# Reordering the odd projection blocks, spreading the LRU hi/lo split over the sample loop, and starting sample-attention preparation earlier

A Trainium2 kernel in raw Bass, reviewed for correctness before it was run.

## The reference

~~~python
import math
import jax
import jax.numpy as jnp
from jax import lax
import numpy as np
D_MODEL = 1024
BATCH = 1
SEQ = 512
DEPTH = 2
DEC_BATCH = 8
DEC_SEQ = 16
PAST_LEN = 128
CHUNK = 64
Q_BLOCK = 128
N_EVEN = (DEPTH + 1) // 2
N_ODD = DEPTH // 2
D_FF = ((8 * D_MODEL // 3 + 127) // 128) * 128
EPS = 1e-6
NEG_INF = -1e30
LRU_W = D_MODEL // 2
LRU_BLOCKS = 8
LRU_BLOCK = LRU_W // LRU_BLOCKS
LRU_C = 8.0
CONV_W = 4
FOX_HEADS = 8
FOX_DH = (D_MODEL // 2) // FOX_HEADS
FOX_W = FOX_HEADS * FOX_DH
EVEN_MIX_W = LRU_W + FOX_W
EVEN_PROJ = 2 * LRU_W + 3 * FOX_W + FOX_HEADS
DIFF_HEADS = 8
DIFF_DH = D_MODEL // (2 * DIFF_HEADS)
DIFF_W = DIFF_HEADS * 2 * DIFF_DH
ROT_DIM = DIFF_DH // 4
ROPE_THETA = 500000.0
kernel_name = 'streaming_hybrid_rglru_fox_diffattn_step'
def _rmsnorm(x, g):
    xf = x.astype(jnp.float32)
    y = xf * lax.rsqrt(jnp.mean(xf * xf, axis=-1, keepdims=True) + EPS)
    return (y * g.astype(jnp.float32)).astype(x.dtype)
def _swiglu(x, w_in, w_out):
    g, u = jnp.split(x @ w_in, 2, axis=-1)
    return (jax.nn.silu(g) * u) @ w_out
def _rope(x, pos):
    half = ROT_DIM // 2
    inv = ROPE_THETA ** (-jnp.arange(half, dtype=jnp.float32) * (2.0 / ROT_DIM))
    ang = pos.astype(jnp.float32)[:, None] * inv[None, :]
    shape = (ang.shape[0],) + (1,) * (x.ndim - 3) + (half,)
    cos = jnp.cos(ang).reshape(shape).astype(x.dtype)
    sin = jnp.sin(ang).reshape(shape).astype(x.dtype)
    x1 = x[..., :half]
    x2 = x[..., half:ROT_DIM]
    return jnp.concatenate([x1 * cos - x2 * sin, x2 * cos + x1 * sin, x[..., ROT_DIM:]], axis=-1)
def _over_query_blocks(fn, qpos, *qs):
    T = qpos.shape[0]
    if T <= Q_BLOCK:
        return fn(qpos, *qs)
    nb = T // Q_BLOCK
    def split(a):
        return jnp.moveaxis(a.reshape(a.shape[0], nb, Q_BLOCK, *a.shape[2:]), 1, 0)
    out = lax.map(lambda args: fn(args[0], *args[1:]),
                  (qpos.reshape(nb, Q_BLOCK),) + tuple(split(a) for a in qs))
    out = jnp.moveaxis(out, 0, 1)
    return out.reshape(out.shape[0], T, *out.shape[3:])
def _causal_conv(u, buf, w, b):
    T = u.shape[1]
    full = jnp.concatenate([buf.astype(u.dtype), u], axis=1)
    y = b
    for j in range(CONV_W):
        y = y + full[:, j:j + T] * w[j]
    return y, full[:, T:]
def _rglru(u, h0, w_gates, b_gates, lam):
    B, T, C = u.shape
    ub = u.reshape(B, T, LRU_BLOCKS, LRU_BLOCK)
    gates = (jnp.einsum('btnc,ncg->btng', ub, w_gates) + b_gates).astype(jnp.float32)
    r = jax.nn.sigmoid(gates[..., :LRU_BLOCK]).reshape(B, T, C)
    i = jax.nn.sigmoid(gates[..., LRU_BLOCK:]).reshape(B, T, C)
    log_a = -LRU_C * r * jax.nn.softplus(-lam.astype(jnp.float32))
    a = jnp.exp(log_a)
    bx = jnp.sqrt(-jnp.expm1(2.0 * log_a)) * (i * u.astype(jnp.float32))
    bx = bx.at[:, 0].add(a[:, 0] * h0.astype(jnp.float32))
    def combine(left, right):
        a_l, b_l = left
        a_r, b_r = right
        return a_l * a_r, a_r * b_l + b_r
    _, h = lax.associative_scan(combine, (a, bx), axis=1)
    return h, h[:, -1]
def _even_mixer(h, pos, fk_past, fv_past, flogf_past, lru_h0, lru_buf,
                w_in, b_f, conv_w, conv_b, w_gates, b_gates, lam, w_out):
    B, T, _ = h.shape
    cuts = [LRU_W, 2 * LRU_W, 2 * LRU_W + FOX_W, 2 * LRU_W + 2 * FOX_W, 2 * LRU_W + 3 * FOX_W]
    u, gate, q, k, v, f_logit = jnp.split(h @ w_in, cuts, axis=-1)
    uc, new_buf = _causal_conv(u, lru_buf, conv_w, conv_b)
    hs, h_last = _rglru(uc, lru_h0, w_gates, b_gates, lam)
    y_a = hs.astype(h.dtype) * jax.nn.gelu(gate)
    q = q.reshape(B, T, FOX_HEADS, FOX_DH) * (FOX_DH ** -0.5)
    k = k.reshape(B, T, FOX_HEADS, FOX_DH)
    v = v.reshape(B, T, FOX_HEADS, FOX_DH)
    logf = jax.nn.log_sigmoid((f_logit + b_f).astype(jnp.float32))
    P = fk_past.shape[1]
    k_all = jnp.concatenate([fk_past.astype(k.dtype), k], axis=1)
    v_all = jnp.concatenate([fv_past.astype(v.dtype), v], axis=1)
    c_all = jnp.cumsum(jnp.concatenate([flogf_past.astype(jnp.float32), logf], axis=1), axis=1)
    c_keys = c_all.transpose(0, 2, 1)[:, :, None, :]
    c_q = c_all[:, P:]
    kpos = jnp.arange(P + T, dtype=jnp.int32)
    def block(qp, qb, cqb):
        s = jnp.einsum('bqhd,bkhd->bhqk', qb, k_all).astype(jnp.float32)
        s = s + cqb.transpose(0, 2, 1)[..., None] - c_keys
        s = jnp.where(qp[:, None] >= kpos[None, :], s, NEG_INF)
        p = jax.nn.softmax(s, axis=-1).astype(v_all.dtype)
        return jnp.einsum('bhqk,bkhd->bqhd', p, v_all)
    y_b = _over_query_blocks(block, pos, q, c_q).reshape(B, T, FOX_W)
    out = jnp.concatenate([y_a, y_b], axis=-1) @ w_out
    return out, (k, v, logf.astype(h.dtype), h_last.astype(h.dtype), new_buf)
def _diff_mixer(h, pos, dk_past, dv_past, w_in, lam_params, subln_g, w_out, lam_init):
    B, T, _ = h.shape
    q, k, v = jnp.split(h @ w_in, 3, axis=-1)
    q = _rope(q.reshape(B, T, DIFF_HEADS, 2, DIFF_DH), pos) * (DIFF_DH ** -0.5)
    k = _rope(k.reshape(B, T, DIFF_HEADS, 2, DIFF_DH), pos)
    v = v.reshape(B, T, DIFF_HEADS, 2 * DIFF_DH)
    P = dk_past.shape[1]
    k_all = jnp.concatenate([dk_past.astype(k.dtype).reshape(B, P, DIFF_HEADS, 2, DIFF_DH), k], axis=1)
    v_all = jnp.concatenate([dv_past.astype(v.dtype), v], axis=1)
    lp = lam_params.astype(jnp.float32)
    lam = jnp.exp(jnp.sum(lp[0] * lp[1])) - jnp.exp(jnp.sum(lp[2] * lp[3])) + lam_init
    kchunk = jnp.arange(P + T, dtype=jnp.int32) // CHUNK
    def block(qp, qb):
        s = jnp.einsum('bqhcd,bkhcd->bhcqk', qb, k_all).astype(jnp.float32)
        s = jnp.where((qp // CHUNK)[:, None] >= kchunk[None, :], s, NEG_INF)
        p = jax.nn.softmax(s, axis=-1)
        a = (p[:, :, 0] - lam * p[:, :, 1]).astype(v_all.dtype)
        return jnp.einsum('bhqk,bkhd->bqhd', a, v_all)
    o = _over_query_blocks(block, pos, q)
    o = _rmsnorm(o, subln_g) * (1.0 - lam_init)
    out = o.reshape(B, T, DIFF_W) @ w_out
    return out, (k.reshape(B, T, DIFF_HEADS, 2 * DIFF_DH), v)
def _trunk(x, pos, fox_k, fox_v, fox_logf, lru_h, lru_conv, diff_k, diff_v,
           norm_g, w_ffn_in, w_ffn_out, w_in_even, b_fox_f, lru_conv_w, lru_conv_b,
           lru_w_gates, lru_b_gates, lru_lambda, w_out_even, w_in_odd, diff_lambda,
           diff_subln_g, w_out_odd):
    new_even, new_odd = [], []
    for l in range(DEPTH):
        g = norm_g[l]
        x = x + 0.5 * _rmsnorm(_swiglu(_rmsnorm(x, g[0]), w_ffn_in[l, 0], w_ffn_out[l, 0]), g[1])
        hn = _rmsnorm(x, g[2])
        if l % 2 == 0:
            e = l // 2
            m, st = _even_mixer(hn, pos, fox_k[e], fox_v[e], fox_logf[e], lru_h[e], lru_conv[e],
                                w_in_even[e], b_fox_f[e], lru_conv_w[e], lru_conv_b[e],
                                lru_w_gates[e], lru_b_gates[e], lru_lambda[e], w_out_even[e])
            new_even.append(st)
        else:
            o = l // 2
            lam_init = 0.8 - 0.6 * math.exp(-0.3 * l)
            m, st = _diff_mixer(hn, pos, diff_k[o], diff_v[o], w_in_odd[o], diff_lambda[o],
                                diff_subln_g[o], w_out_odd[o], lam_init)
            new_odd.append(st)
        x = x + _rmsnorm(m, g[3])
        x = x + 0.5 * _rmsnorm(_swiglu(_rmsnorm(x, g[4]), w_ffn_in[l, 1], w_ffn_out[l, 1]), g[5])
    even = [jnp.stack(z) for z in zip(*new_even)]
    odd = [jnp.stack(z) for z in zip(*new_odd)]
    return x, even, odd
def setup_inputs(seed: int = 0) -> dict:
    key = jax.random.key(seed)
    ks = jax.random.split(key, 24)
    nrm = jax.random.normal
    f32 = jnp.float32
    u = jax.random.uniform(ks[18], (N_EVEN, LRU_W), f32, 0.9, 0.999)
    s = u ** (1.0 / LRU_C)
    return {
        'x_prompt': nrm(ks[0], (BATCH, SEQ, D_MODEL), f32),
        'x_sample': nrm(ks[1], (DEC_BATCH, DEC_SEQ, D_MODEL), f32),
        'cache_fox_k': nrm(ks[2], (N_EVEN, DEC_BATCH, PAST_LEN, FOX_HEADS, FOX_DH), f32),
        'cache_fox_v': nrm(ks[3], (N_EVEN, DEC_BATCH, PAST_LEN, FOX_HEADS, FOX_DH), f32),
        'cache_fox_logf': jax.nn.log_sigmoid(2.0 + 0.5 * nrm(ks[4], (N_EVEN, DEC_BATCH, PAST_LEN, FOX_HEADS), f32)),
        'state_lru_h': 0.5 * nrm(ks[5], (N_EVEN, DEC_BATCH, LRU_W), f32),
        'state_lru_conv': nrm(ks[6], (N_EVEN, DEC_BATCH, CONV_W - 1, LRU_W), f32),
        'cache_diff_k': nrm(ks[7], (N_ODD, DEC_BATCH, PAST_LEN, DIFF_HEADS, 2 * DIFF_DH), f32),
        'cache_diff_v': nrm(ks[8], (N_ODD, DEC_BATCH, PAST_LEN, DIFF_HEADS, 2 * DIFF_DH), f32),
        'norm_g': 1.0 + 0.05 * nrm(ks[9], (DEPTH, 6, D_MODEL), f32),
        'w_ffn_in': nrm(ks[10], (DEPTH, 2, D_MODEL, 2 * D_FF), f32) * D_MODEL ** -0.5,
        'w_ffn_out': nrm(ks[11], (DEPTH, 2, D_FF, D_MODEL), f32) * D_FF ** -0.5,
        'w_in_even': nrm(ks[12], (N_EVEN, D_MODEL, EVEN_PROJ), f32) * D_MODEL ** -0.5,
        'b_fox_f': 2.0 + 0.5 * nrm(ks[13], (N_EVEN, FOX_HEADS), f32),
        'lru_conv_w': nrm(ks[14], (N_EVEN, CONV_W, LRU_W), f32) * CONV_W ** -0.5,
        'lru_conv_b': 0.01 * nrm(ks[15], (N_EVEN, LRU_W), f32),
        'lru_w_gates': nrm(ks[16], (N_EVEN, LRU_BLOCKS, LRU_BLOCK, 2 * LRU_BLOCK), f32) * LRU_BLOCK ** -0.5,
        'lru_b_gates': 0.01 * nrm(ks[17], (N_EVEN, LRU_BLOCKS, 2 * LRU_BLOCK), f32),
        'lru_lambda': jnp.log(s) - jnp.log1p(-s),
        'w_out_even': nrm(ks[19], (N_EVEN, EVEN_MIX_W, D_MODEL), f32) * EVEN_MIX_W ** -0.5,
        'w_in_odd': nrm(ks[20], (N_ODD, D_MODEL, 3 * DIFF_W), f32) * D_MODEL ** -0.5,
        'diff_lambda': 0.1 * nrm(ks[21], (N_ODD, 4, DIFF_DH), f32),
        'diff_subln_g': 1.0 + 0.05 * nrm(ks[22], (N_ODD, 2 * DIFF_DH), f32),
        'w_out_odd': nrm(ks[23], (N_ODD, DIFF_W, D_MODEL), f32) * DIFF_W ** -0.5,
    }
def reference(x_prompt, x_sample, cache_fox_k, cache_fox_v, cache_fox_logf, state_lru_h,
              state_lru_conv, cache_diff_k, cache_diff_v, norm_g, w_ffn_in, w_ffn_out,
              w_in_even, b_fox_f, lru_conv_w, lru_conv_b, lru_w_gates, lru_b_gates,
              lru_lambda, w_out_even, w_in_odd, diff_lambda, diff_subln_g, w_out_odd):
    weights = (norm_g, w_ffn_in, w_ffn_out, w_in_even, b_fox_f, lru_conv_w, lru_conv_b,
               lru_w_gates, lru_b_gates, lru_lambda, w_out_even, w_in_odd, diff_lambda,
               diff_subln_g, w_out_odd)
    B, S, _ = x_prompt.shape
    dt = x_prompt.dtype
    y_prompt, pe, po = _trunk(
        x_prompt, jnp.arange(S, dtype=jnp.int32),
        jnp.zeros((N_EVEN, B, 0, FOX_HEADS, FOX_DH), dt),
        jnp.zeros((N_EVEN, B, 0, FOX_HEADS, FOX_DH), dt),
        jnp.zeros((N_EVEN, B, 0, FOX_HEADS), dt),
        jnp.zeros((N_EVEN, B, LRU_W), dt),
        jnp.zeros((N_EVEN, B, CONV_W - 1, LRU_W), dt),
        jnp.zeros((N_ODD, B, 0, DIFF_HEADS, 2 * DIFF_DH), dt),
        jnp.zeros((N_ODD, B, 0, DIFF_HEADS, 2 * DIFF_DH), dt),
        *weights)
    past = cache_fox_k.shape[2]
    T = x_sample.shape[1]
    y_sample, se, so = _trunk(
        x_sample, past + jnp.arange(T, dtype=jnp.int32),
        cache_fox_k, cache_fox_v, cache_fox_logf, state_lru_h, state_lru_conv,
        cache_diff_k, cache_diff_v, *weights)
    p_fox_k, p_fox_v, p_fox_logf, p_lru_h, p_lru_conv = pe
    p_diff_k, p_diff_v = po
    s_fox_k, s_fox_v, s_fox_logf, s_lru_h, s_lru_conv = se
    s_diff_k, s_diff_v = so
    return (y_prompt, y_sample,
            p_fox_k, p_fox_v, p_fox_logf, p_lru_h, p_lru_conv, p_diff_k, p_diff_v,
            s_fox_k, s_fox_v, s_fox_logf, s_lru_h, s_lru_conv, s_diff_k, s_diff_v)
_drawn_inputs = setup_inputs
def setup_inputs(seed=0):
    import zlib
    import numpy as np
    out = dict(_drawn_inputs(seed))
    spreads = {}
    factors = {'lru_b_gates': 8.0}
    for name, (base, spread) in spreads.items():
        noise = np.random.default_rng([zlib.crc32(name.encode()), seed]).standard_normal(out[name].shape)
        drawn = base * np.exp(spread * noise) if base else spread * noise
        out[name] = jnp.asarray(drawn.astype(out[name].dtype))
    for name, factor in factors.items():
        out[name] = (out[name] * factor).astype(out[name].dtype)
    return out
~~~

## The kernel before

This version passed the check below.

Parts that the change does not touch are left out, as marked.

~~~python
from contextlib import ExitStack
import concourse.bass as bass
from concourse import mybir
F32 = mybir.dt.float32
F32R = mybir.dt.float32r
ACT = mybir.ActivationFunctionType
ALU = mybir.AluOpType
AX = mybir.AxisListType
P = 128
EPS = 1e-6
D = 1024
KD = D // P
SEQ = 512
NS, TS = 8, 16
PAST = 128
TOK = SEQ + NS * TS
NT = TOK // P
NP = SEQ // P
FF = 2816
KF = FF // P
HALVES = [(0, 256), (256, 384)]
LW = 512
CL = LW // P
NH = 8
DH = 64
CW = 4
UP = CW - 1 + SEQ
US = CW - 1 + TS
UW = UP + NS * US
CHUNK = 64
NEG = -1e30
LAM_INIT = 0.8 - 0.6 * 2.718281828459045 ** -0.3
BW = 512
SLOT = BW + TOK
C_ID, C_UT, C_ONE, C_SL, C_NT, C_NC, C_UB = (i * P for i in (0, 1, 2, 5, 6, 7, 8))
C_COS = 9 * P
C_SIN = C_COS + NT * 8
C_NS = C_SIN + NT * 8
C_ALL = C_NS + TS
R_BUF, R_H0, R_CW, R_CB, R_LAM, R_BR, R_BI = 0, 24, 32, 36, 37, 38, 39
R_ALL = 40
UNITS = {}
# ... lines 43 to 48 left out
RESULT = [(UNITS[_n], KD if _n[1] == "O" else KF) for _n in ("B0", "EO", "B1", "B2", "OO", "B3")]
CHUNKS = {"A0": 0, "EG": KF, "A1": KF + CL, "A2": 2 * KF + CL, "A3": 3 * KF + CL}
XT = {"pre0": 0, "pre1": 5, "yE": 10, "pre2": 15, "pre3": 20, "pre4": 25, "yO": 30, "pre5": 35}
READY = {"pre0": 0, "pre1": 5, "pre2": 10, "pre3": 15, "pre4": 20, "yO": 25, "pre5": 30}
GAIN_PRE = [(0, 0), (0, 2), (0, 4), (1, 0), (1, 2), (1, 4)]
GAIN_POST = [(0, 1), (0, 3), (0, 5), (1, 1), (1, 3), (1, 5)]
STEP = [0.5, 1.0, 0.5, 0.5, 1.0, 0.5]
def build_trunk(nc, a, o):
    ctx = ExitStack()
    with ctx:
        def sb(name, shape, dt=F32):
            return ctx.enter_context(nc.sbuf_tensor(name, shape, dt))
        def sem(name):
            return ctx.enter_context(nc.semaphore(name))
# ... lines 63 to 76 left out
        ps = ctx.enter_context(nc.psum_tensor("ps", [P, 8, 512], F32))
# ... lines 78 to 206 left out
        def sp_unit(sp, u, it, src):
            if it is not None or u >= 4:
                sp.wait_ge(lo_done, (u - 3) + 4 * it if it is not None else u - 3)
            dst = raw[:, u % 4, 0:src.shape[-1]] if len(src.shape) == 2 else \
                raw[:, u % 4, :].rearrange("p (k n) -> p k n", n=P)
            sp.dma_start(dst, src).then_inc(raw_in[u % 4], 16)
        def sp_pairs(sp, name, w, stride, pairs):
# ... lines 214 to 225 left out
            with sp.Fori(1, pairs // 2, 1) as it:
                some(0, it)
        def sp_rows(sp, u0, w, blocks, rows):
            for b, c0 in enumerate(blocks):
                wb = w[:, c0:c0 + BW].rearrange("(k p) n -> p k n", p=P)
# ... lines 231 to 242 left out
        def sp_caches(sp, odd):
            w = (1 + odd) * 512
            kc, vc = (a["cache_diff_k"], a["cache_diff_v"]) if odd else (a["cache_fox_k"], a["cache_fox_v"])
            def keys(s):
                if s >= 2:
                    sp.wait_ge(kt_mm, NS * odd + s - 1)
                if odd:
                    for m in range(2):
                        sp.dma_start(raw[:, s % 2, m * BW:(m + 1) * BW].rearrange("p (h d) -> p h d", d=DH),
                                     kc[0, s][:, :, m * DH:(m + 1) * DH]).then_inc(kc_in[s % 2], 16)
                else:
                    sp.dma_start(raw[:, s % 2, 0:w], kc[0, s].rearrange("t h d -> t (h d)")).then_inc(kc_in[s % 2], 16)
# ... lines 255 to 267 left out
        def _(sp):
            for t in range(NT):
                src = a["x_prompt"][0, t * P:(t + 1) * P, :] if t < NP else \
                    a["x_sample"].rearrange("s t d -> (s t) d")
                sp.dma_start(x[:, t, :], src).then_inc(x_in[t], 16)
            sp_ffn(sp, 0)
            sp_pairs(sp, "EG", a["w_in_even"][0], LW, CL)
            sp_rows(sp, UNITS["ET"], a["w_in_even"][0], [3 * LW, 2 * LW, 4 * LW], KD)
            sp_caches(sp, 0)
            sp_rows(sp, UNITS["EO"], a["w_out_even"][0], [0, BW], KD)
            sp_ffn(sp, 1)
            sp_ffn(sp, 2)
            sp_rows(sp, UNITS["OT"], a["w_in_odd"][0], [D, D + BW, 2 * D, 2 * D + BW, 0, BW], KD)
            sp_caches(sp, 1)
            sp_rows(sp, UNITS["OO"], a["w_out_odd"][0], [0, BW], KD)
            sp_ffn(sp, 3)
            for t in range(NT):
                sp.wait_ge(x_done, 5 * 5 + t + 1)
                dst = o["y_prompt"][0, t * P:(t + 1) * P, :] if t < NP else \
                    o["y_sample"].rearrange("s t d -> (s t) d")
                sp.dma_start(dst, x[:, t, :]).then_inc(out_sem, 16)
            sp.wait_ge(out_sem, 16 * NT)
        def act_hi(act, u, it, n):
            act.wait_ge(raw_in[u % 4], 16 * (u // 4 + 1) + (0 if it is None else 16 * it))
            if it is not None or u >= 2:
                act.wait_ge(used, u - 1 if it is None else (u - 1) + 4 * it)
            return nc.scalar.activation(w_hi[:, u % 2, 0:n], raw[:, u % 4, 0:n], ACT.Copy)
        def dve_lo(dve, u, it, n):
            dve.wait_ge(hi_done, u + 1 if it is None else (u + 1) + 4 * it)
# ... lines 297 to 301 left out
        def act_hi_b(act, u, it, k):
            act_hi(act, u, it, BW)
            nc.scalar.activation(w_hi[:, u % 2, BW:SLOT], at_chunk(k, it), ACT.Copy).then_inc(hi_done, 1)
        def dve_lo_b(dve, u, it, k):
            dve_lo(dve, u, it, BW)
            nc.vector.tensor_tensor(w_lo[:, u % 2, BW:SLOT], at_chunk(k, it),
                                    w_hi[:, u % 2, BW:SLOT].bitcast(F32), ALU.subtract).then_inc(lo_done, 1)
        def reg(base, it, per):
            return base if it is None else base + it * per
# ... lines 311 to 315 left out
        FFN_A = ["A0", "A1", "A2", "A3"]
# ... lines 317 to 397 left out
        def pe_pairs(pe, name, p, chunks, meanwhile=None):
# ... lines 399 to 432 left out
            with pe.Fori(1, chunks // 2, 1) as it:
                chunk(0, it)
                chunk(1, it)
        def pe_row_unit(pe, u, it, k, lhs, banks, start, stop, before=None, done=None):
            pe.wait_ge(lo_done, reg(u + 1, it, 2))
            wh, wl = w_hi[:, u % 2, 0:BW], w_lo[:, u % 2, 0:BW]
# ... lines 439 to 488 left out
        def act_result(act, p, n, tiles=range(NT)):
            for t in tiles:
                if t < NT - 1:
                    act.wait_ge(m_mm, 4 * (2 * p + n) + t + 1)
                else:
                    act.wait_ge(used, RESULT[p][0] + RESULT[p][1] * (n + 1))
                nc.scalar.activation(tok[:, t, n * BW:(n + 1) * BW], bank(out_bank(n, t)), ACT.Copy).then_inc(m_out, 1)
        last_square = []
        def act_norm(act, p, nxt=None):
# ... lines 498 to 578 left out
        def act_xt(act, name, j, t, c0=0):
            i = XT[name] + j
            act.wait_ge(xt_ps, i + 1)
            if name == "yO":
                act.wait_ge(subg_done, 1)
                nc.scalar.activation(xT_hi[:, :, t * P:(t + 1) * P], xt_src(j, 0), ACT.Copy, scale=sub_g).then_inc(xt_hi, 1)
            else:
                nc.scalar.activation(xT_hi[:, c0:KD, t * P:(t + 1) * P], xt_src(j, c0), ACT.Copy).then_inc(xt_hi, 1)
        def dve_xt(dve, name, j, t, c0=0):
            i = XT[name] + j
# ... lines 589 to 591 left out
            if name == "yO":
                dve.wait_ge(subg_done, 1)
                nc.vector.scalar_tensor_tensor(lo, xt_src(j, 0), sub_g, hi, ALU.mult, ALU.subtract).then_inc(xt_lo, 1)
            else:
                nc.vector.tensor_tensor(lo, xt_src(j, c0), hi, ALU.subtract).then_inc(xt_lo, 1)
        def pool_gain_post(pool, p):
            if p:
# ... lines 599 to 617 left out
        def pe_blocks(pe, name, first, blocks, t0, start=None, between=None):
            def one(b, it):
                def free(t):
                    if start and it is None and b == 0:
                        start(t)
                    elif t0 or b or it is not None:
                        pe.wait_ge(t_out, reg(t0 + 5 * (b - 1) + t + 1, it, 5))
                for k in range(KD):
                    u = UNITS[name] + (first + b) * KD + k
# ... lines 627 to 644 left out
            elif blocks > 1:
                with pe.Fori(1, blocks, 1) as it:
                    one(0, it)
        def act_blocks(act, name, dests, t0, scales, before):
            for b in range(len(dests)):
                for k in range(2, KD + (2 if b + 1 < len(dests) else 0)):
# ... lines 651 to 653 left out
        def act_block_out(act, name, b, dest, t0, scale):
            for t in range(NT):
                if t < NT - 1:
                    act.wait_ge(t_mm, 4 * (t0 // 5 + b) + t + 1)
                else:
                    act.wait_ge(used, UNITS[name] + (b + 1) * KD)
                nc.scalar.activation(dest(t), bank(t), ACT.Copy, scale=scale).then_inc(t_out, 1)
        def dve_units(dve, u0, count):
            with dve.Fori(0, count // 4, 1) as it:
                for j in range(4):
# ... lines 664 to 672 left out
        def pe_tr_odd(pe, i0):
            for t in range(NT):
                if t == NP:
                    pe.wait_ge(pairs_done, i0 // 10)
                for j in range(2):
                    pe_tr(pe, i0 + 2 * t + j, (scratch if t == NP else tok[:, t, :])[:, j * BW:(j + 1) * BW])
        def dve_pairs(dve, k):
            dve.wait_ge(rope_done, k + 1)
            nc.vector.tensor_copy(scratch[:, :].rearrange("p (m h d) -> p m h d", m=2, d=DH),
                                  tok[:, NP, :].rearrange("p (h m d) -> p m h d", m=2, d=DH)).then_inc(pairs_done, 1)
        def dve_tr(dve, i, dst):
            dve.wait_ge(tr_mm, i + 1)
            nc.vector.tensor_copy(dst, bank(5 + i % 2).rearrange("p (c n) -> p c n", n=P)).then_inc(tr_out, 1)
        def pe_mix_out(pe, name, p, y):
            for n in range(2):
                banks = [out_bank(n, t) for t in range(NT)]
                def free(t):
                    if n == 0 and t == 0:
                        pe.wait_ge(xt_lo, XT[y] + NT)
                        if y == "yE":
                            pe.wait_ge(lru_end, 1)
                    if n == 1 and banks[t] < 5:
                        pe.wait_ge(m_out, 10 * p + banks[t] + 1)
                for k in range(KD - 2 * n):
                    u = UNITS[name] + n * KD + k
                    pe_row_unit(pe, u, None, k, xt_lhs, banks, k == 0, k == KD - 1,
                                before=free if k == 0 else None, done=m_mm if k == KD - 1 else None)
            pe_last_units(pe, UNITS[name] + 2 * KD - 2, KD - 2, xt_lhs, banks)
        def act_mix_out(act, name, p):
            u0 = UNITS[name]
            for i in range(KD + 2):
                act_hi(act, u0 + i, None, BW).then_inc(hi_done, 1)
            act_result(act, p, 0)
            for i in range(KD + 2, 2 * KD):
                act_hi(act, u0 + i, None, BW).then_inc(hi_done, 1)
        def kv(odd):
            return (kTO, vO, KD) if odd else (kTE, vE, CL)
        def s_banks(s):
            return 2 + 3 * (s % 2)
        def pe_sample(pe, odd):
# ... lines 713 to 741 left out
            def turn(s):
                g = NS * odd + s
                pe.wait_ge(sa_done, g + 1)
                if g:
                    pe.wait_ge(sat_done, g)
                nc.tensor.transpose(bank(7, P), sa[:, 0:P], ident).then_inc(sat_mm, 1)
                if s == NS - 1:
                    nc.tensor.transpose(bank(6, P), sa[:, P:2 * P], ident).then_inc(pn_mm, 1)
            def output(s):
                g = NS * odd + s
                pe.wait_ge(sat_done, g + 1)
                pe.wait_ge(vc_in[s % 2], 16 * (NS // 2 * odd + s // 2 + 1))
                if g:
                    pe.wait_ge(so_done, g)
                for c in range(n):
                    mm = nc.tensor.matmul(bank(4, w, c * w), raw[:, 2 + s % 2, c * P:(c + 1) * P],
                                          sat[:, c * w:(c + 1) * w], start=True, stop=True)
                mm.then_inc(so_mm, 1)
            pe.wait_ge(t_out, 15 + 30 * odd)
            pe.wait_ge(tr_out, 10 + 20 * odd)
            if not odd:
                pe.wait_ge(cq_done, 1)
            keys(0)
            for s in range(NS + 1):
                if s < NS:
                    scores(s)
                if s:
                    turn(s - 1)
                if s + 1 < NS:
                    keys(s + 1)
                if s:
                    output(s - 1)
            pe.wait_ge(pn_done, odd + 1)
            wn = NH // n * P
            for c in range(n):
                mm = nc.tensor.matmul(psf[:, 2 * 512 + c * wn:2 * 512 + (c + 1) * wn], v[:, NP, c * P:(c + 1) * P],
# ... lines 778 to 780 left out
            for c in range(n):
                mm = nc.tensor.transpose(psf[:, 5 * 512 + c * P:5 * 512 + (c + 1) * P], view(scratch, c * P, P), ident)
            mm.then_inc(sot_mm, 1)
        def act_sample(act, odd):
            kT, v, n = kv(odd)
            sp_, sat = s_sp[odd], s_sat[odd]
            def keys(s):
                g = NS * odd + s
                act.wait_ge(kt_mm, g + 1)
                if s >= 2:
                    act.wait_ge(ssc_mm, g - 1)
                if s == 0:
                    act.wait_ge(rope_done if odd else lru_end, 2 if odd else 1)
                nc.scalar.activation(kts[s % 2][:, 0:n, 0:PAST], psf[:, 0:n * P].rearrange("p (c t) -> p c t", t=PAST),
                                     ACT.Copy).then_inc(kt_done, 1)
            def exps(s):
                g = NS * odd + s
                act.wait_ge(smax_done, g + 1)
                if g:
                    act.wait_ge(sa_done, g)
                for m in range(1 + odd):
                    e = nc.scalar.activation(sp_[:, m, :], bank(s_banks(s) + m, PAST + TS), ACT.Exp,
                                             bias=rneg[:, m, s % 2:s % 2 + 1], accum_out=rsum[:, m, s % 2:s % 2 + 1])
                e.then_inc(sp_done, 1)
            def turn(s):
                g = NS * odd + s
                act.wait_ge(sat_mm, g + 1)
                if g:
                    act.wait_ge(so_mm, g)
                nc.scalar.activation(sat, bank(7, P), ACT.Copy).then_inc(sat_done, 1)
            keys(0)
            for s in range(NS + 1):
                if s:
                    turn(s - 1)
                if s < NS:
                    exps(s)
                if s + 1 < NS:
                    keys(s + 1)
        def dve_sample(dve, odd):
            kT, v, n = kv(odd)
            qT = qTO if odd else qTE
            sp_, sa = s_sp[odd], s_sa[odd]
            m = 1 + odd
            ot = view(scratch, 0, n, P)
            if not odd:
                dve.wait_ge(lf_in, 16)
                link(dve, nc.vector.tensor_scalar(nlb.rearrange("p (h q) -> p h q", q=TS),
                                                  lgf[:, NP, :].unsqueeze(2).to_broadcast([P, NH, TS]),
                                                  -1.0, None, ALU.mult))
            if not odd:
                for i in range(2):
                    nc.vector.memset(kts[i][:, CL, :], 0.0)
                    nc.vector.memset(kts[i][:, CL + 1, PAST:], 0.0)
                    nc.vector.tensor_copy(kts[i][:, CL + 1, 0:PAST], con[:, C_SL:C_SL + PAST])
            link(dve, nc.vector.memset(qbd, 0.0) if odd else nc.vector.memset(qbd[:, 0:CL * P + P], 0.0))
            def fill(s):
                g, q0 = NS * odd + s, SEQ + TS * s
                if g:
                    dve.wait_ge(ssc_mm, g)
                if odd:
                    for c in range(4):
                        j, m = c % 2, c // 2
                        nc.vector.tensor_copy(
                            qbd[64 * j:64 * j + 64, BW * m:BW * m + CL * (P + 2 * TS)]
                            .rearrange("p (i x) -> p i x", i=CL)[:, :, TS * j:TS * (j + 1)],
                            qT[64 * j:64 * j + 64, CL * m:CL * (m + 1), q0:q0 + TS])
                else:
                    for j in range(2):
                        nc.vector.tensor_copy(
                            qbd[64 * j:64 * j + 64, TS * j:TS * j + CL * (P + 2 * TS)]
                            .rearrange("p (c x) -> p c x", x=P + 2 * TS)[:, :, 0:TS],
                            qT[64 * j:64 * j + 64, :, q0:q0 + TS])
                    nc.vector.tensor_tensor(prod.rearrange("p (h q) -> p h q", q=TS),
                                            lgf[:, NP, :].unsqueeze(2).to_broadcast([P, NH, TS]),
# ... lines 855 to 858 left out
                    nc.vector.tensor_copy(kts[s % 2][:, CL, PAST:], con[:, C_UB + TS * s:C_UB + TS * (s + 1)])
                nc.vector.tensor_copy(kts[s % 2][:, 0:n, PAST:PAST + TS], kT[:, :, q0:q0 + TS]).then_inc(qb_done, 1)
            def softmax(s):
                g, b, j = NS * odd + s, s_banks(s), s % 2
# ... lines 863 to 885 left out
            def out(s):
                dve.wait_ge(so_mm, NS * odd + s + 1)
                if odd:
                    nc.vector.tensor_copy(ot[:, :, TS * s:TS * (s + 1)],
                                          bank(4, P).rearrange("p (h q) -> p h q", q=TS)).then_inc(so_done, 1)
                else:
                    for j in range(2):
                        oc = nc.vector.tensor_copy(ot[64 * j:64 * j + 64, :, TS * s:TS * (s + 1)],
                                                   ps[64 * j:64 * j + 64, 4, 0:P]
                                                   .rearrange("p (c x) -> p c x", x=2 * TS)[:, :, TS * j:TS * (j + 1)])
                    oc.then_inc(so_done, 1)
            fill(0)
            for s in range(NS):
                softmax(s)
                if s + 1 < NS:
                    fill(s + 1)
                if s:
                    out(s - 1)
                normalize(s)
            dve.wait_ge(pn_mm, odd + 1)
            mine = con[:, C_UB:C_UB + P].rearrange("p (s q) -> p s q", q=TS)[:, :, TS - 1]
            nc.vector.tensor_tensor(pn_b, bank(6, P).rearrange("p (h q) -> p h q", q=TS).unsqueeze(2).to_broadcast([P, NH, NS, TS]),
                                    mine.unsqueeze(1).unsqueeze(3).to_broadcast([P, NH, NS, TS]), ALU.mult).then_inc(pn_done, 1)
            out(NS - 1)
            dve.wait_ge(so_done, NS * (odd + 1))
            dve.wait_ge(sn_mm, odd + 1)
            if odd:
                nc.vector.tensor_tensor(ot, ot, psf[:, 2 * 512:2 * 512 + D].rearrange("p (h x) -> p h x", x=P),
                                        ALU.add).then_inc(sn_done, 1)
            else:
                for j in range(2):
                    rows = slice(64 * j, 64 * j + 64)
                    oc = nc.vector.tensor_tensor(ot[rows], ot[rows], psf[rows, 2 * 512:2 * 512 + D]
                                                 .rearrange("p (c e x) -> p c e x", c=CL, e=2)[:, :, j, :], ALU.add)
                oc.then_inc(sn_done, 1)
# ... lines 921 to 929 left out
        NSTEP = NP * NH
        BEHIND = (3, 2)
# ... lines 932 to 993 left out
        def act_prompt(act, odd):
# ... lines 995 to 997 left out
            for j in range(NSTEP + d):
                if j < NSTEP:
# ... lines 1000 to 1002 left out
                    if not odd and i == 0:
# ... lines 1004 to 1006 left out
                        elif h == 0:
                            act.wait_ge(sot_done, 1)
                        nc.scalar.activation(negc[:, h % 2, :], bank(6), ACT.Copy).then_inc(nc_done, 1)
                    act.wait_ge(s_ready, g + 1)
                    r = slice(n % 4, n % 4 + 1)
# ... lines 1012 to 1023 left out
                if j >= d:
# ... lines 1025 to 1031 left out
                    nc.scalar.activation(pt, bank((4 if odd else 2) + n % 2, w).rearrange("p (k n) -> p k n", n=P),
                                         ACT.Copy).then_inc(pt_done, 1)
        def dve_prompt(dve, odd):
            st = steps(odd)
# ... lines 1036 to 1071 left out
            def out(n, i, h):
                g = g0 + n
                dve.wait_ge(pv_mm, g + 1)
                if odd:
                    nc.vector.tensor_copy(tok[:, i, h * P:(h + 1) * P], bank(6 + n % 2, P)).then_inc(o_done, 1)
                else:
                    dve.wait_ge(c_done, g + 1)
# ... lines 1079 to 1111 left out
        def dve_even_pairs(dve):
# ... lines 1113 to 1117 left out
            for c in range(CL):
# ... lines 1119 to 1128 left out
                for half in range(2):
                    at0, w = HALVES[half]
                    half_ready(dve, u0, c0, c, None, 1, half)
                    nc.vector.tensor_copy(gate[:, c, at0:at0 + w], bank(4 * (c % 2) + 2 + half, w)).then_inc(h_done, 1)
                dve_lo(dve, u0 + 2 * c + 3, None, n).then_inc(lo_done, 1)
                dve.wait_ge(h_done, 2 * (c0 + c + 1))
# ... lines 1135 to 1155 left out
        def act_forget(act):
            act.wait_ge(f_mm, 1)
            for half, (at0, w) in enumerate(HALVES):
                nc.scalar.activation(f_rows[:, at0:at0 + w], ps[0:2 * NH, 5 + half, 0:w], ACT.Copy).then_inc(f_out, 1)
        def pe_forget_turn(pe):
            pe.wait_ge(f_out, 2)
# ... lines 1162 to 1195 left out
        LRU_AT = [(4, 5, 6), (7, 10, 11), (12, 13, 14), (15, 18, 19)]
        K_AT, Q_AT = 20, 22
# ... lines 1198 to 1232 left out
        def pe_between(pe, m):
# ... lines 1234 to 1240 left out
            if m == K_AT:
                pe.wait_ge(i_done, CL)
                pe_cumulate(pe)
                pe.wait_ge(t_out, 5)
                for t in range(NT):
                    pe_tr(pe, t, tok[:, t, LW:D])
            if m == Q_AT:
                pe.wait_ge(t_out, 10)
                for t in range(NT):
                    pe_tr(pe, NT + t, tok[:, t, 0:LW])
        def act_lru(act, c, step):
            if step == 0:
                act.wait_ge(gate_mm, c + 1)
                if c:
                    act.wait_ge(ya_done, c)
                nc.scalar.activation(r_c, psf[:, 5 * 512:5 * 512 + TOK], ACT.Sigmoid,
                                     bias=par[:, c, R_BR:R_BR + 1]).then_inc(r_done, 1)
# ... lines 1258 to 1269 left out
        def act_even_blocks(act):
            act_forget(act)
            dests = [(lambda t: tok[:, t, LW:D], 1.0), (lambda t: tok[:, t, 0:LW], DH ** -0.5),
                     (lambda t: vE[:, t, :], 1.0)]
            for m in range(3, 3 * KD):
                act_hi(act, UNITS["ET"] + m, None, BW).then_inc(hi_done, 1)
                if m == 3:
                    act.wait_ge(e_abs, 1)
                    nc.scalar.activation(lst2, lst1, ACT.Exp, scale=-1.0).then_inc(e_exp, 1)
                if m % KD == 1 and m > KD:
                    b = m // KD - 1
                    act_block_out(act, "ET", b, dests[b][0], 0, dests[b][1])
                for c in range(CL):
                    for step in range(3):
                        if LRU_AT[c][step] == m:
                            act_lru(act, c, step)
            act_block_out(act, "ET", 2, dests[2][0], 0, dests[2][1])
            act.wait_ge(ya_done, CL)
            nc.scalar.activation(xT_hi[:, 0:CL, :], gate, ACT.Copy).then_inc(ya_hi, 1)
        def dve_even_blocks(dve):
            link(dve, nc.vector.memset(hl, 0.0))
            for m in range(3, 3 * KD):
                dve_lo(dve, UNITS["ET"] + m, None, BW).then_inc(lo_done, 1)
                if m == 3:
                    dve_forget(dve)
                for c in range(CL):
                    for step in range(3):
                        if LRU_AT[c][step] == m:
                            dve_lru(dve, c, step)
                if m == K_AT + 2:
                    dve.wait_ge(cq_mm, 1)
                    nc.vector.tensor_copy(cq, bank(7, NP * NH, 64).rearrange("p (t h) -> p t h", h=NH)).then_inc(cq_done, 1)
                    dve.wait_ge(ya_done, CL)
                    for t in range(NT):
                        dve_tr(dve, t, tile_of(kTE, t))
            for t in range(NT):
                dve_tr(dve, NT + t, tile_of(qTE, t))
            dve.wait_ge(ya_hi, 1)
            nc.vector.tensor_tensor(xT_lo[:, 0:CL, :], gate, xT_hi[:, 0:CL, :].bitcast(F32),
                                    ALU.subtract).then_inc(lru_end, 1)
        def dve_lru(dve, c, step):
            g_c = gelu_g[:, c, :]
            if step == 0:
                dve.wait_ge(i_done, c + 1)
                dve.wait_ge(conv_done, c + 1)
                link(dve, nc.vector.tensor_tensor(i_c, i_c, conv_u[:, c, :], ALU.mult))
                dve.wait_ge(gs_done, c + 1)
                link(dve, nc.vector.tensor_tensor(g_c, g_c, gate[:, c, :], ALU.mult))
            elif step == 1:
                dve.wait_ge(t_done, c + 1)
                d_c = conv_u[:, c, :]
                link(dve, nc.vector.tensor_scalar(d_c, t_c, 1.0, None, ALU.add))
# ... lines 1322 to 1330 left out
            else:
# ... lines 1332 to 1337 left out
                nc.vector.tensor_copy(hl[:, c, 1:9].unsqueeze(2), samples(t_c)[:, :, TS - 1:TS]).then_inc(hl_ready, 1)
                nc.vector.tensor_tensor(gate[:, c, :], t_c, g_c, ALU.mult).then_inc(ya_done, 1)
        def pe_last_rows(pe):
            pe.wait_ge(hl_ready, CL)
# ... lines 1342 to 1344 left out
        def rope(dve, k):
# ... lines 1346 to 1353 left out
            nc.vector.tensor_tensor(x1, rot[0], rot[1], ALU.subtract)
            nc.vector.tensor_tensor(x2, rot[2], rot[3], ALU.add).then_inc(rope_done, 1)
        def tile_of(t, n):
            return t[:, :, n * P:(n + 1) * P]
        A, E, O = (lambda f: (UNITS["A%d" % f], D)), (UNITS["EG"], D), (UNITS["OT"], BW)
        @block.scalar
        def _(act):
# ... lines 1361 to 1364 left out
            nc.scalar.activation(lamc[:, 2:4], lamc[:, 0:2], ACT.Exp).then_inc(lam_exp, 1)
            nc.scalar.activation(wf[:, :, 0:NH], wf_raw, ACT.Copy).then_inc(wf_hi_done, 1)
            act_ffn(act, 0, 0)
            act_norm(act, 0, E)
# ... lines 1369 to 1371 left out
            act.wait_ge(hl_ps, 1)
            nc.scalar.activation(hl_rows[0:64, :], ps[0:64, 7, :], ACT.Copy).then_inc(hl_copied, 1)
            act_prompt(act, 0)
            for t in range(NT):
                act_xt(act, "yE", t, t, CL)
            act_mix_out(act, "EO", 1)
            act_norm(act, 1, A(1))
            act_ffn(act, 1, 2)
            act_norm(act, 2, A(2))
            act_ffn(act, 2, 3)
            act_norm(act, 3, O)
            def before(b):
                if b == 4:
                    act.wait_ge(tr_mm, 20)
                    act.wait_ge(k_out, 64)
            act_blocks(act, "OT", [lambda t: tok[:, t, 0:BW], lambda t: tok[:, t, BW:D],
                                   lambda t: vO[:, t, 0:BW], lambda t: vO[:, t, BW:D],
                                   lambda t: tok[:, t, 0:BW], lambda t: tok[:, t, BW:D]],
                       15, [1.0] * 4 + [DH ** -0.5] * 2, before)
            act_sample(act, 1)
            act_prompt(act, 1)
            for j in range(NT):
                act_xt(act, "yO", j, (j + NP) % NT)
            act_mix_out(act, "OO", 4)
            act_norm(act, 4, A(3))
            act_ffn(act, 3, 5)
            act_norm(act, 5)
        @block.vector
        def _(dve):
            for t in range(NT):
                dve.wait_ge(x_in[t], 16)
# ... lines 1403 to 1410 left out
            dve.wait_ge(wf_hi_done, 1)
            nc.vector.tensor_tensor(wf[:, :, NH:], wf_raw, wf[:, :, 0:NH].bitcast(F32), ALU.subtract).then_inc(wf_lo_done, 1)
            dve.wait_ge(par_ps, 1)
            nc.vector.tensor_copy(par[:, :, :], bank(7, CL * R_ALL).rearrange("p (c r) -> p c r", r=R_ALL)).then_inc(par_done, 1)
# ... lines 1415 to 1420 left out
            for t in range(NT):
                dve_xt(dve, "yE", t, t, CL)
            dve_units(dve, UNITS["EO"], 2 * KD)
            dve_norm(dve, 1, A(1))
            dve_ffn(dve, 1)
            dve_norm(dve, 2, A(2))
            dve_ffn(dve, 2)
            dve_norm(dve, 3, O)
            u = UNITS["OT"]
            dve_units(dve, u + 2, 2 * KD)
            dve.wait_ge(t_out, 15 + 10)
            rope(dve, 0)
            dve_pairs(dve, 0)
            dve_units(dve, u + 2 + 2 * KD, KD)
            for t in range(NT):
                for j in range(2):
                    dve_tr(dve, 10 + 2 * t + j, tile_of(kTO, t)[:, 4 * j:4 * j + 4, :])
            dve_units(dve, u + 2 + 3 * KD, 3 * KD - 2)
            dve.wait_ge(t_out, 15 + 30)
            rope(dve, 1)
            dve_pairs(dve, 1)
            for t in range(NT):
                for j in range(2):
                    dve_tr(dve, 20 + 2 * t + j, tile_of(qTO, t)[:, 4 * j:4 * j + 4, :])
            dve_sample(dve, 1)
            dve_prompt(dve, 1)
            for j in range(NT):
                dve_xt(dve, "yO", j, (j + NP) % NT)
            dve_units(dve, UNITS["OO"], 2 * KD)
            dve_norm(dve, 4, A(3))
            dve_ffn(dve, 3)
            dve_norm(dve, 5)
        @block.tensor
        def _(pe):
# ... lines 1455 to 1464 left out
            pe_blocks(pe, "ET", 0, 3, 0,
                      lambda t: pe.wait_ge(h_done, 2 * (CHUNKS["EG"] + CL) - (0 if t == 4 else 2)),
                      lambda m: pe_between(pe, m))
            pe_sample(pe, 0)
# ... lines 1469 to 1478 left out
            pe_norm(pe, 4)
            pe_blocks(pe, "OT", 0, 3, 15, lambda t: pe.wait_ge(xt_lo, XT["pre4"] + NT))
            pe.wait_ge(rope_done, 1)
            pe_tr_odd(pe, 10)
            pe_blocks(pe, "OT", 3, 3, 30)
            pe.wait_ge(rope_done, 2)
            pe_tr_odd(pe, 20)
            pe_sample(pe, 1)
# ... lines 1487 to 1495 left out
        def _(pool):
# ... lines 1497 to 1505 left out
            pool.dma_start(prow[R_BR:R_BI + 1, :].rearrange("j (n g) -> j n g", g=DH),
                           a["lru_b_gates"][0].rearrange("n (j g) -> j n g", g=DH)).then_inc(par_in, 16)
            pool.dma_start(wf_raw, a["w_in_even"][0].rearrange("(k p) n -> p k n", p=P)[:, :, 2 * LW + 3 * LW:])\
                .then_inc(par_in, 16)
# ... lines 1510 to 1528 left out
            def store(name, tile, done):
                pool.dma_start(o["p_" + name][0, 0].rearrange("(t p) h d -> p t (h d)", p=P), tile[:, 0:NP, :])\
                    .then_inc(done, 16)
                pool.dma_start(o["s_" + name][0].rearrange("s t h d -> (s t) (h d)"), tile[:, NP, :]).then_inc(done, 16)
            pool.wait_ge(t_out, 5)
            store("fox_k", tok[:, :, LW:D], k_out)
            pool.wait_ge(t_out, 15)
            store("fox_v", vE, v_out)
            pool.wait_ge(logf_done, 1)
# ... lines 1538 to 1543 left out
                pool.dma_start(dst.rearrange(form) if form else dst, hl_rows[r:r + n, :]).then_inc(out_sem2, 16)
            pool.wait_ge(out_sem2, 16 * 6)
            pool_norm(pool, 1)
            pool_gain_post(pool, 2)
            pool_gain_pre(pool, 3)
            pool_norm(pool, 2)
            pool_gain_post(pool, 3)
            pool_gain_pre(pool, 4)
            pool_norm(pool, 3)
            pool.dma_start(sub_g, a["diff_subln_g"][0].unsqueeze(1)).then_inc(subg_in, 16)
            pool.wait_ge(rope_done, 1)
            store("diff_k", tok, k_out)
            pool.wait_ge(t_out, 15 + 20)
            store("diff_v", vO, v_out)
            for k in range(NT):
                pool.wait_ge(sq_done, k + 1)
                nc.gpsimd.tensor_scalar(s_ss, s_ss, 1.0 / P, EPS, ALU.mult, ALU.add).then_inc(gs, 1)
                pool_count[0] += 1
                pool.wait_ge(gs, pool_count[0])
                nc.gpsimd.tensor_tensor(s_rs, s_ss, nhalf.to_broadcast([P, NH]), ALU.pow).then_inc(srs_done, 1)
            pool_gain_post(pool, 4)
            pool_gain_pre(pool, 5)
            pool_norm(pool, 4)
            pool_gain_post(pool, 5)
            pool_norm(pool, 5)
_INS = ['x_prompt', 'x_sample', 'cache_fox_k', 'cache_fox_v', 'cache_fox_logf', 'state_lru_h', 'state_lru_conv',
        'cache_diff_k', 'cache_diff_v', 'norm_g', 'w_ffn_in', 'w_ffn_out', 'w_in_even', 'b_fox_f', 'lru_conv_w',
        'lru_conv_b', 'lru_w_gates', 'lru_b_gates', 'lru_lambda', 'w_out_even', 'w_in_odd', 'diff_lambda',
        'diff_subln_g', 'w_out_odd']
def _group(prefix, b, t):
# ... lines 1574 to 1577 left out
_OUTS = [('y_prompt', (1, SEQ, D)), ('y_sample', (NS, TS, D))] + _group('p_', 1, SEQ) + _group('s_', NS, TS)
def _constants():
# ... lines 1580 to 1589 left out
    pos = np.concatenate([np.arange(SEQ), PAST + np.tile(np.arange(TS), NS)]).astype(np.float32).reshape(NT, P).T
# ... lines 1591 to 1596 left out
def kernel(**inputs):
# ... lines 1598 to 1602 left out
    for name, v in [(n, inputs[n]) for n in _INS] + [("consts", _constants())]:
        v = _np.ascontiguousarray(v)
        arrays["in_" + name] = v
        ins[name] = nc.dram_tensor("in_" + name, v.shape, F32, kind="ExternalInput").ap()
    for name, shape in _OUTS:
        outs[name] = nc.dram_tensor("out_" + name, shape, F32, kind="ExternalOutput").ap()
# ... lines 1609 to 1612 left out
~~~

## The change

The change shortens the serial stretch between the projection blocks and sample attention. In the odd layer the second value block moves behind both query blocks, so rotary embedding of the queries on the Vector engine overlaps the last block's matmuls. In the even layer the hi/lo split of the LRU output is cut into four chunk-sized pieces inside the first four sample iterations. Constant and zero fills for the sample phase move to a separate function called earlier, and the first key transposes start once only their own PSUM banks are drained.

~~~diff
--- before.py
+++ after.py
@@ -276,9 +276,9 @@
             sp_caches(sp, 0)
             sp_rows(sp, UNITS["EO"], a["w_out_even"][0], [0, BW], KD)
             sp_ffn(sp, 1)
             sp_ffn(sp, 2)
-            sp_rows(sp, UNITS["OT"], a["w_in_odd"][0], [D, D + BW, 2 * D, 2 * D + BW, 0, BW], KD)
+            sp_rows(sp, UNITS["OT"], a["w_in_odd"][0], [D, D + BW, 2 * D, 0, BW, 2 * D + BW], KD)
             sp_caches(sp, 1)
             sp_rows(sp, UNITS["OO"], a["w_out_odd"][0], [0, BW], KD)
             sp_ffn(sp, 3)
             for t in range(NT):
@@ -689,9 +689,9 @@
                 def free(t):
                     if n == 0 and t == 0:
                         pe.wait_ge(xt_lo, XT[y] + NT)
                         if y == "yE":
-                            pe.wait_ge(lru_end, 1)
+                            pe.wait_ge(lru_end, CL)
                     if n == 1 and banks[t] < 5:
                         pe.wait_ge(m_out, 10 * p + banks[t] + 1)
                 for k in range(KD - 2 * n):
                     u = UNITS[name] + n * KD + k
@@ -756,13 +756,14 @@
                 for c in range(n):
                     mm = nc.tensor.matmul(bank(4, w, c * w), raw[:, 2 + s % 2, c * P:(c + 1) * P],
                                           sat[:, c * w:(c + 1) * w], start=True, stop=True)
                 mm.then_inc(so_mm, 1)
-            pe.wait_ge(t_out, 15 + 30 * odd)
+            pe.wait_ge(t_out, 12 + 30 * odd)
             pe.wait_ge(tr_out, 10 + 20 * odd)
             if not odd:
                 pe.wait_ge(cq_done, 1)
             keys(0)
+            pe.wait_ge(t_out, 15 + 30 * odd)
             for s in range(NS + 1):
                 if s < NS:
                     scores(s)
                 if s:
@@ -789,9 +790,9 @@
                 act.wait_ge(kt_mm, g + 1)
                 if s >= 2:
                     act.wait_ge(ssc_mm, g - 1)
                 if s == 0:
-                    act.wait_ge(rope_done if odd else lru_end, 2 if odd else 1)
+                    act.wait_ge(rope_done if odd else ya_done, 2 if odd else CL)
                 nc.scalar.activation(kts[s % 2][:, 0:n, 0:PAST], psf[:, 0:n * P].rearrange("p (c t) -> p c t", t=PAST),
                                      ACT.Copy).then_inc(kt_done, 1)
             def exps(s):
                 g = NS * odd + s
@@ -815,14 +816,11 @@
                 if s < NS:
                     exps(s)
                 if s + 1 < NS:
                     keys(s + 1)
-        def dve_sample(dve, odd):
-            kT, v, n = kv(odd)
-            qT = qTO if odd else qTE
-            sp_, sa = s_sp[odd], s_sa[odd]
-            m = 1 + odd
-            ot = view(scratch, 0, n, P)
+                if not odd and s < CL:
+                    nc.scalar.activation(xT_hi[:, s, :], gate[:, s, :], ACT.Copy).then_inc(ya_hi, 1)
+        def dve_sample_prepare(dve, odd):
             if not odd:
                 dve.wait_ge(lf_in, 16)
                 link(dve, nc.vector.tensor_scalar(nlb.rearrange("p (h q) -> p h q", q=TS),
                                                   lgf[:, NP, :].unsqueeze(2).to_broadcast([P, NH, TS]),
@@ -832,8 +830,14 @@
                     nc.vector.memset(kts[i][:, CL, :], 0.0)
                     nc.vector.memset(kts[i][:, CL + 1, PAST:], 0.0)
                     nc.vector.tensor_copy(kts[i][:, CL + 1, 0:PAST], con[:, C_SL:C_SL + PAST])
             link(dve, nc.vector.memset(qbd, 0.0) if odd else nc.vector.memset(qbd[:, 0:CL * P + P], 0.0))
+        def dve_sample(dve, odd):
+            kT, v, n = kv(odd)
+            qT = qTO if odd else qTE
+            sp_, sa = s_sp[odd], s_sa[odd]
+            m = 1 + odd
+            ot = view(scratch, 0, n, P)
             def fill(s):
                 g, q0 = NS * odd + s, SEQ + TS * s
                 if g:
                     dve.wait_ge(ssc_mm, g)
@@ -901,8 +905,12 @@
                     fill(s + 1)
                 if s:
                     out(s - 1)
                 normalize(s)
+                if not odd and s < CL:
+                    dve.wait_ge(ya_hi, s + 1)
+                    nc.vector.tensor_tensor(xT_lo[:, s, :], gate[:, s, :], xT_hi[:, s, :].bitcast(F32),
+                                            ALU.subtract).then_inc(lru_end, 1)
             dve.wait_ge(pn_mm, odd + 1)
             mine = con[:, C_UB:C_UB + P].rearrange("p (s q) -> p s q", q=TS)[:, :, TS - 1]
             nc.vector.tensor_tensor(pn_b, bank(6, P).rearrange("p (h q) -> p h q", q=TS).unsqueeze(2).to_broadcast([P, NH, NS, TS]),
                                     mine.unsqueeze(1).unsqueeze(3).to_broadcast([P, NH, NS, TS]), ALU.mult).then_inc(pn_done, 1)
@@ -1283,10 +1291,8 @@
                     for step in range(3):
                         if LRU_AT[c][step] == m:
                             act_lru(act, c, step)
             act_block_out(act, "ET", 2, dests[2][0], 0, dests[2][1])
-            act.wait_ge(ya_done, CL)
-            nc.scalar.activation(xT_hi[:, 0:CL, :], gate, ACT.Copy).then_inc(ya_hi, 1)
         def dve_even_blocks(dve):
             link(dve, nc.vector.memset(hl, 0.0))
             for m in range(3, 3 * KD):
                 dve_lo(dve, UNITS["ET"] + m, None, BW).then_inc(lo_done, 1)
@@ -1301,13 +1307,11 @@
                     nc.vector.tensor_copy(cq, bank(7, NP * NH, 64).rearrange("p (t h) -> p t h", h=NH)).then_inc(cq_done, 1)
                     dve.wait_ge(ya_done, CL)
                     for t in range(NT):
                         dve_tr(dve, t, tile_of(kTE, t))
+                    dve_sample_prepare(dve, 0)
             for t in range(NT):
                 dve_tr(dve, NT + t, tile_of(qTE, t))
-            dve.wait_ge(ya_hi, 1)
-            nc.vector.tensor_tensor(xT_lo[:, 0:CL, :], gate, xT_hi[:, 0:CL, :].bitcast(F32),
-                                    ALU.subtract).then_inc(lru_end, 1)
         def dve_lru(dve, c, step):
             g_c = gelu_g[:, c, :]
             if step == 0:
                 dve.wait_ge(i_done, c + 1)
@@ -1380,15 +1384,15 @@
             act_norm(act, 2, A(2))
             act_ffn(act, 2, 3)
             act_norm(act, 3, O)
             def before(b):
-                if b == 4:
+                if b == 3:
                     act.wait_ge(tr_mm, 20)
                     act.wait_ge(k_out, 64)
             act_blocks(act, "OT", [lambda t: tok[:, t, 0:BW], lambda t: tok[:, t, BW:D],
-                                   lambda t: vO[:, t, 0:BW], lambda t: vO[:, t, BW:D],
-                                   lambda t: tok[:, t, 0:BW], lambda t: tok[:, t, BW:D]],
-                       15, [1.0] * 4 + [DH ** -0.5] * 2, before)
+                                   lambda t: vO[:, t, 0:BW], lambda t: tok[:, t, 0:BW],
+                                   lambda t: tok[:, t, BW:D], lambda t: vO[:, t, BW:D]],
+                       15, [1.0] * 3 + [DH ** -0.5] * 2 + [1.0], before)
             act_sample(act, 1)
             act_prompt(act, 1)
             for j in range(NT):
                 act_xt(act, "yO", j, (j + NP) % NT)
@@ -1434,12 +1438,14 @@
             dve_units(dve, u + 2 + 2 * KD, KD)
             for t in range(NT):
                 for j in range(2):
                     dve_tr(dve, 10 + 2 * t + j, tile_of(kTO, t)[:, 4 * j:4 * j + 4, :])
-            dve_units(dve, u + 2 + 3 * KD, 3 * KD - 2)
-            dve.wait_ge(t_out, 15 + 30)
+            dve_units(dve, u + 2 + 3 * KD, 2 * KD)
+            dve.wait_ge(t_out, 15 + 25)
             rope(dve, 1)
             dve_pairs(dve, 1)
+            dve_units(dve, u + 2 + 5 * KD, KD - 2)
+            dve_sample_prepare(dve, 1)
             for t in range(NT):
                 for j in range(2):
                     dve_tr(dve, 20 + 2 * t + j, tile_of(qTO, t)[:, 4 * j:4 * j + 4, :])
             dve_sample(dve, 1)
@@ -1552,9 +1558,9 @@
             pool_norm(pool, 3)
             pool.dma_start(sub_g, a["diff_subln_g"][0].unsqueeze(1)).then_inc(subg_in, 16)
             pool.wait_ge(rope_done, 1)
             store("diff_k", tok, k_out)
-            pool.wait_ge(t_out, 15 + 20)
+            pool.wait_ge(t_out, 15 + 30)
             store("diff_v", vO, v_out)
             for k in range(NT):
                 pool.wait_ge(sq_done, k + 1)
                 nc.gpsimd.tensor_scalar(s_ss, s_ss, 1.0 / P, EPS, ALU.mult, ALU.add).then_inc(gs, 1)
~~~

## The check

The check is the build for the chip, then a run in the instruction-level simulator with its race detector on. The run must end, and the outputs must be finite and agree with the reference within bounds. The ways it can end:

A. it passes
B. a data race: two accesses to the same memory (SBUF, PSUM or DRAM) that nothing orders, a PSUM bank conflict among them
C. a semaphore race: a wait that different increments can meet, or an increment or clear that is not ordered with a wait and can change what the wait sees
D. deadlock or hang: instructions wait on each other for ever, whether the build finds the cycle, the simulator stops, or the run times out
E. NaN or inf turns up in an output or on the way
F. wrong values: finite, but they differ from the reference by more than the check allows
G. a read of memory that was never written or still holds another tile's data, or an access out of bounds
H. the build refuses the kernel: no space, an operand or instruction that the hardware rules do not allow, or a check of the builder such as low-precision accumulation
I. the chip stops the program with an error

## The review, before the run

**Odd block order.** The columns are now `[D, D + BW, 2 * D, 0, BW, 2 * D + BW]`, that is K0, K1, V0, Q0, Q1, V1. The destinations and the scales `[1.0] * 3 + [DH ** -0.5] * 2 + [1.0]` follow the same order. Q0 is the first block to overwrite K in `tok`. Its guard (`tr_mm` 20, `k_out` 64) moved to `b == 3`, which matches. The transposes it needs are issued by PE before block 3, and the Pool store it needs depends only on `rope_done` 1, so there is no cycle.

**t_out counts.** The odd blocks end at 20, 25, 30, 35, 40 and 45. Q1 ends at 40, and `rope(dve, 1)` waits for `15 + 25`. V1 ends at 45, and the Pool store of `diff_v` now waits for `15 + 30`. Both are right.

**Unit counts on DVE.** Units 2–17, 18–25, 26–41 and 42–47 cover the block set once. PE needs lo through unit 39 before t_out can reach 40. DVE has delivered through 41 before it waits, and ACT has issued hi through 41 before block 4's output. There is no deadlock.

**scratch and tok during the overlapped rope.** `dve_pairs(dve, 1)` overwrites `scratch` only after DVE has waited for `tr_mm` 20 in `dve_tr`. Rope 0 already ran among in-flight units, so the rope temporaries tolerate live weights and xT.

**Early `keys(0)`.** t_out 12 (or 42) means tiles 0 and 1 of the last block are drained. The transposes go to `psf[:, 0:n * P]`, which is bank 0 for even and banks 0–1 for odd. ACT may still be reading banks 2–4. `scores` starts after the full 15 or 45. No bank conflict.

**LRU split in the loop.**
- ACT reads `gate` after `ya_done` CL, waited for in `keys(0)`.
- It overwrites `xT_hi` only after `act_block_out` waited for `used` at the end of ET, so PE has finished reading it.
- DVE waits for `ya_hi` at `s + 1`, and PE waits for `lru_end` at CL, against four increments.

**Cycle test.** ACT's increment in trip s follows `keys(s + 1)`. That needs PE's `scores(s)`, `turn(s - 1)` and key transposes, which need DVE only through `fill(s)` and `normalize(s - 1)`. DVE waits after `normalize(s)`, so the loop closes without a hang.

**Least trusted place: `dve_sample_prepare`.** It now runs while projection units are still in flight.
- Even: it is called at m = 22, before lo of unit 23. It waits for `lf_in`, whose DMA is not shown. If that DMA sat behind a wait for all ET lo units, DVE would wait for itself. If it is an early load, or is issued before such a wait, it is safe.
- Even: it writes `nlb`, `kts` and `qbd` while PE may still read xT and the weight slots, and while `gate` is live until trip 3. Sharing with ordinary LRU temporaries is covered by the preceding `dve.wait_ge(ya_done, CL)`. Sharing with `gate`, xT or the weight slots would not be.
- The old ACT wait for `lru_end` hints at an overlay with LRU storage. However, the matching odd wait for `rope_done` is already implied by `kt_mm` through `tr_out`, so these waits look conservative. Replacing it with `ya_done` suggests the overlay ends with the temporaries.
- Odd: the `qbd` memset now precedes PE's last units and the transposes of `tok` and `scratch`. It is safe if `qbd` has storage apart from these.

**Other points.** `lgf` was consumed by `pe_cumulate`, and DVE has just waited for `cq_mm`. The memsets keep their `link` before `fill`. Slicing the split per chunk leaves the arithmetic unchanged. `dve_units` with count 6 makes one loop trip plus a remainder of 2. The old count of 22 also left 2, and single-trip loops already exist.

All visible counts and orders close. What remains is hidden aliasing and the source of `lf_in`.

A 0.65, B 0.13, C 0.02, D 0.09, E 0.02, F 0.06, G 0.02, H 0.01, I 0.00

Forecast: A

## The result

The version failed with a data race.

~~~text
RaceCondition: Single-core race (core 0)
READ(arena) without proper synchronization with prior op WRITE(arena) which is DVE instruction #417, but this READ is only synchronized with DVE instructions through #415.
Prior Instruction I-4729 : DVE TensorCopy wait:S[tr_mm]>=10 out=[dt.float32@arena_set+8300:[[15360, 128], [640, 4], [1, 128]]] in=[dt.float32@ps_set+3072:[[4096, 128], [1, 512]]]  update:S[tr_out]++1
Current Instruction I-4730 : DVE TensorCopy out=[dt.float32@att_set+2304:[[3456, 64], [160, 4], [1, 16]]] in=[dt.float32@arena_set+8300:[[15360, 64], [640, 4], [1, 16]]] 
~~~

## The repair

A later version passed the same check. Against the failing version:

~~~diff
--- before.py
+++ after.py
@@ -819,19 +819,18 @@
                     keys(s + 1)
                 if not odd and s < CL:
                     nc.scalar.activation(xT_hi[:, s, :], gate[:, s, :], ACT.Copy).then_inc(ya_hi, 1)
         def dve_sample_prepare(dve, odd):
             if not odd:
                 dve.wait_ge(lf_in, 16)
                 link(dve, nc.vector.tensor_scalar(nlb.rearrange("p (h q) -> p h q", q=TS),
                                                   lgf[:, NP, :].unsqueeze(2).to_broadcast([P, NH, TS]),
                                                   -1.0, None, ALU.mult))
-            if not odd:
                 for i in range(2):
                     nc.vector.memset(kts[i][:, CL, :], 0.0)
                     nc.vector.memset(kts[i][:, CL + 1, PAST:], 0.0)
                     nc.vector.tensor_copy(kts[i][:, CL + 1, 0:PAST], con[:, C_SL:C_SL + PAST])
             link(dve, nc.vector.memset(qbd, 0.0) if odd else nc.vector.memset(qbd[:, 0:CL * P + P], 0.0))
         def dve_sample(dve, odd):
             kT, v, n = kv(odd)
             qT = qTO if odd else qTE
             sp_, sa = s_sp[odd], s_sa[odd]
@@ -892,18 +891,19 @@
                 if odd:
                     nc.vector.tensor_copy(ot[:, :, TS * s:TS * (s + 1)],
                                           bank(4, P).rearrange("p (h q) -> p h q", q=TS)).then_inc(so_done, 1)
                 else:
                     for j in range(2):
                         oc = nc.vector.tensor_copy(ot[64 * j:64 * j + 64, :, TS * s:TS * (s + 1)],
                                                    ps[64 * j:64 * j + 64, 4, 0:P]
                                                    .rearrange("p (c x) -> p c x", x=2 * TS)[:, :, TS * j:TS * (j + 1)])
                     oc.then_inc(so_done, 1)
+            dve.wait_ge(tr_out, 10 + 20 * odd)
             fill(0)
             for s in range(NS):
                 softmax(s)
                 if s + 1 < NS:
                     fill(s + 1)
                 if s:
                     out(s - 1)
                 normalize(s)
                 if not odd and s < CL:
~~~

## Which parts matter

Each of these was run through the same check:

- only the part of the repair at lines 828 to 828 (from `if not odd:`) of the failing version: failed with a data race, as before
- only the part of the repair at lines 901 to 901 (from `fill(0)`) of the failing version: passed the check

## Why

**The fault.** The read has no wait on the write just before it on the same engine. The write is the last even query transpose on the Vector engine. The loop `for t in range(NT): dve_tr(dve, NT + t, tile_of(qTE, t))` ends at t = 4. There i = 9, the wait is for `tr_mm` 10, and columns 512 to 639 of `qTE` are written. That is I-4729 in the message: `wait:S[tr_mm]>=10`, output `[[15360, 128], [640, 4], [1, 128]]` at arena offset 8300.

The read is the first instruction of `fill(0)`. With s = 0, `q0 = SEQ + TS * s` is 512, and `qT[64 * j:64 * j + 64, :, q0:q0 + TS]` with j = 0 takes 16 columns of each of the four chunks. That is I-4730, at the same offset 8300 with `[[15360, 64], [640, 4], [1, 16]]`. Its output step of 160 is `P + 2 * TS`, the layout of `qbd`.

`fill` waits only under `if g:`, and g is 0 here. So nothing stands between the two instructions.

**What ordered them before.** In the old version `dve_sample` opened with the preparation, which ended in `link(dve, nc.vector.memset(qbd, 0.0) if odd else ...)`. The body of `link` is left out. By its use it makes the engine wait for the linked instruction, and so for everything before it. That call came after the query transposes and before `fill(0)`. It therefore fenced `qTE` as well as `qbd`, although its text names only `qbd`.

The change moved the call into `dve_sample_prepare`, which now runs ahead of the query transposes. The fence still covers the memsets but no longer the query transposes. Another old step between the two, the `xT_lo` subtract behind `dve.wait_ge(ya_hi, 1)`, also moved away.

**"Synchronized through #415".** Transposes i = 7, 8 and 9 are consecutive Vector instructions, so #417 as i = 9 makes #415 i = 7. The transposes alternate between two PSUM banks (`bank(5 + i % 2)`). It is plausible that PE waits for copy i = 7 before it writes that bank for i = 9, so that `tr_mm` 10 implies `tr_out` 8. `pe_tr` is left out, so this is inferred.

**The repair.** `dve.wait_ge(tr_out, 10 + 20 * odd)` before `fill(0)` makes the engine wait for its own last copy to complete. The even layer increments `tr_out` ten times. The odd layer adds ten for keys and ten for queries, hence 30. With this part alone the check passed. It is a real ordering on a completion semaphore, so it cures the race rather than hiding it.

The removal of the second `if not odd:` only merges two adjacent blocks under the same condition. Alone it failed as before, and it has nothing to do with the fault.

**Not settled.** The odd layer has the same gap: `dve_sample_prepare(dve, 1)` precedes the `qTO` transposes, and `fill(0)` follows them. Its g is 8, so it waits for `ssc_mm` 8, which the even layer's samples already reached. The run stopped at the even race, so an odd failure by itself was not run. The part of the repair that passed covers both.

## On a chip

It may do harm: the Trainium skill's page "VectorE: DVE Perf Modes" reports stale data in same-engine reads after writes with no semaphore, among them a copy of the tail of a tile just written. Whether these particular columns would come back stale is not shown: the four runs read start each 128-column chunk, so the last of them ends 112 elements before the end of the write, while the page's measured case was about the last 32 bf16 columns.

## The review in hindsight

The review chose A. The step that fell short is "The memsets keep their `link` before `fill`." That sentence is true, but it asked only whether the instructions inside `dve_sample_prepare` were still ordered with their own readers. It did not ask which earlier instructions that `link` had been fencing where it stood before.

The printed code shows the gap. In the odd layer the order is `dve_sample_prepare(dve, 1)`, then the `dve_tr` loop into `qTO`, then `dve_sample(dve, 1)`. The new `dve_sample` issues nothing before `fill(0)`. `fill(0)` reads `qT` at `q0` = 512, inside the tile written last. Only PE waits for `tr_out` in the printed code (`pe.wait_ge(tr_out, 10 + 20 * odd)`), and a wait on PE does not by itself hold DVE.

The review did name `dve_sample_prepare` as the least trusted place, but for hidden storage overlap and the source of `lf_in`. The passing run with that function otherwise in place bears out neither suspicion. "All visible counts and orders close" passed over the read after write within DVE.

## What to carry to other kernels

When a call that waits for an instruction's own completion is moved, list every earlier instruction on that engine which it also fenced, not just the buffer it names. For each read right behind the old position, find the write it depends on and the wait that still orders the two. Program order on the Vector engine is not such a wait: the Trainium skill reports stale same-engine reads, and here one wait on the writer's own completion semaphore was enough to pass.
